# A change to a kernel

A Trainium2 kernel in raw Bass for eight cores. Each change is traced through the code before it is run; then its result is given, and at the end why.

## The inputs

From the reference program:

~~~python
D_MODEL = 1024
BATCH = 8
SEQ = 2048
DEPTH = 1
D_MIX = 2 * D_MODEL
D_A = D_MIX // 2
D_B = D_MIX - D_A
A_GROUPS = 8
A_GROUP_DIM = D_A // A_GROUPS
A_CHUNK = 128
B_HEADS = 4
B_DK = D_B // 2 // B_HEADS
B_DV = D_B // B_HEADS
B_GATE_RANK = 16
B_GATE_TAU = 16.0
B_CHUNK = 64
D_IN = 3 * D_A + 2 * B_HEADS * B_DK + 2 * D_B + B_GATE_RANK
EPS = 1e-6
def setup_inputs(seed: int = 0) -> dict:
    key = jax.random.key(seed)
    ks = jax.random.split(key, 13)
    f32 = jnp.float32
    nrm = lambda k, shp, sc: jax.random.normal(k, shp, f32) * sc
    return {
        "x": jax.random.normal(ks[0], (BATCH, SEQ, D_MODEL), f32),
        "pre_norm_g": 1.0 + nrm(ks[1], (DEPTH, D_MODEL), 0.02),
        "w_in": nrm(ks[2], (DEPTH, D_MODEL, D_IN), D_MODEL ** -0.5),
        "w_a2": nrm(ks[3], (DEPTH, B_GATE_RANK, B_HEADS * B_DK), B_GATE_RANK ** -0.5),
        "b_a2": nrm(ks[4], (DEPTH, B_HEADS * B_DK), 0.1),
        "a_ln_g": 1.0 + nrm(ks[5], (DEPTH, D_A), 0.02),
        "a_ln_b": nrm(ks[6], (DEPTH, D_A), 0.02),
        "a_w_s": nrm(ks[7], (DEPTH, A_GROUPS, A_CHUNK, A_CHUNK), A_CHUNK ** -0.5),
        "a_b_s": 1.0 + nrm(ks[8], (DEPTH, A_GROUPS, A_CHUNK), 0.02),
        "b_norm_g": 1.0 + nrm(ks[9], (DEPTH, D_B), 0.02),
        "w_out": nrm(ks[10], (DEPTH, D_MIX, D_MODEL), D_MIX ** -0.5),
        "post_norm_g": 1.0 + nrm(ks[11], (DEPTH, D_MODEL), 0.02),
    }
~~~

## The kernel

This version passes the check below.

~~~python
import math
import numpy as np
import concourse.bass as bass
import concourse.mybir as mybir
from concourse.bass_utils import run_bass_kernel_spmd
F32 = mybir.dt.float32
BF16 = mybir.dt.bfloat16
AF = mybir.ActivationFunctionType
ALU = mybir.AluOpType
D = 1024
SEQ = 2048
NT = SEQ // 128
D_IN = 6160
EPS = 1e-6
C_AU, C_AV, C_AG, C_Q, C_K, C_V, C_BG, C_LR = 0, 1024, 2048, 3072, 3584, 4096, 5120, 6144
WBLOCKS = [("lr", C_LR, 16), ("v0", C_V, 512), ("q", C_Q, 512), ("k", C_K, 512), ("v1", C_V + 512, 512),
           ("bg0", C_BG, 512), ("bg1", C_BG + 512, 512), ("av0", C_AV, 512), ("av1", C_AV + 512, 512),
           ("au0", C_AU, 512), ("au1", C_AU + 512, 512), ("ag0", C_AG, 512), ("ag1", C_AG + 512, 512)]
G = 4
K_ID, K_TRIL, K_END = 0, 128, 256
def host_consts():
    c = np.zeros((128, K_END), np.float32)
    c[:, K_ID:K_ID + 128] = np.eye(128, dtype=np.float32)
    j = np.arange(128)[:, None]
    i = np.arange(128)[None, :]
    c[:, K_TRIL:K_TRIL + 128] = (j <= i).astype(np.float32)
    return c
def relayout_w_in(w):
    w3 = w.reshape(8, 128, D_IN).transpose(1, 0, 2)
    parts = [w3[:, :, c0:c0 + n].reshape(128, 8 * n) for (k, c0, n) in WBLOCKS]
    return np.ascontiguousarray(np.concatenate(parts, axis=1))
def relayout_w_out(w):
    return np.ascontiguousarray(w.reshape(16, 128, 2, 512).transpose(1, 2, 0, 3)).reshape(128, 16 * D)
NB = 6
def list_of_uses(ntiles):
    uses = []
    uses += [("hT", 0), ("lr", 0), ("hT", 1), ("gl", 0), ("lr", 1), ("hT", 2), ("v0", 0), ("gl", 1), ("lr", 2), ("v0", 1), ("hT", 3),
             ("gl", 2), ("lr", 3), ("v0", 2), ("gl", 3), ("v0", 3)]
    uses += [("q", 0), ("q", 1), ("q", 2), ("q", 3), ("k", 0), ("k", 1), ("kdT", 0), ("sc", 0), ("k", 2), ("v1", 0), ("kdT", 1), ("sc", 1),
             ("k", 3), ("v1", 1), ("kdT", 2), ("sc", 2), ("v1", 2), ("kdT", 3), ("sc", 3), ("v1", 3)]
    for t in range(G):
        uses += [("bg0", t), ("bg1", t)]
        uses += [("Q", t - 1)] if t in (1, 2) else []
        uses += [("boT", t - 1)] if t else []
        uses += [("kv0", t), ("kv1", t)]
    uses += [("av0", 0), ("av1", 0), ("boT", G - 1), ("au0", 0), ("au1", 0)]
    for t in range(1, G):
        uses += [("av0", t), ("av1", t), ("sp0", t - 1), ("sp1", t - 1), ("ag0", t - 1), ("ag1", t - 1), ("au0", t), ("au1", t)]
    uses += [("sp0", G - 1), ("sp1", G - 1), ("hT", G), ("ag0", G - 1), ("ag1", G - 1), ("lr", G), ("gl", G)]
    for t in range(G, ntiles):
        more = t + 1 < ntiles
        uses += [("v0", t), ("v1", t), ("av0", t), ("av1", t)]
        uses += [("boT", t - 1)] if t > G else []
        uses += [("hT", t + 1)] if more else []
        uses += [("q", t), ("k", t), ("au0", t), ("au1", t)]
        uses += [("lr", t + 1)] if more else []
        uses += [("kdT", t), ("sc", t), ("sp0", t), ("sp1", t), ("bg0", t), ("bg1", t), ("kv0", t), ("kv1", t), ("ag0", t), ("ag1", t)]
        uses += [("gl", t + 1)] if more else []
    return uses + [("boT", ntiles - 1)]
def build_nc(ntiles=NT):
    nc = bass.Bass("TRN2", target_bir_lowering=False, dynamic_dma_scratch_size=4096)
    seq = ntiles * 128
    x = nc.dram_tensor("x", [seq, D], F32, kind="ExternalInput").ap()
    pre_g = nc.dram_tensor("pre_g", [128, 8], F32, kind="ExternalInput").ap()
    w_in = nc.dram_tensor("w_in", [128, 8 * D_IN], F32, kind="ExternalInput").ap()
    w_a2 = nc.dram_tensor("w_a2", [16, 512], F32, kind="ExternalInput").ap()
    b_a2 = nc.dram_tensor("b_a2", [1, 512], F32, kind="ExternalInput").ap()
    ln_g = nc.dram_tensor("ln_g", [128, 8], F32, kind="ExternalInput").ap()
    ln_b = nc.dram_tensor("ln_b", [1, D], F32, kind="ExternalInput").ap()
    w_s = nc.dram_tensor("w_s", [128, 1024], F32, kind="ExternalInput").ap()
    b_s = nc.dram_tensor("b_s", [1, 1024], F32, kind="ExternalInput").ap()
    bn_g = nc.dram_tensor("bn_g", [128, 8], F32, kind="ExternalInput").ap()
    w_out = nc.dram_tensor("w_out", [128, 16 * D], F32, kind="ExternalInput").ap()
    post_g = nc.dram_tensor("post_g", [1, D], F32, kind="ExternalInput").ap()
    consts = nc.dram_tensor("consts", [128, K_END], F32, kind="ExternalInput").ap()
    out = nc.dram_tensor("out", [seq, D], F32, kind="ExternalOutput").ap()
    LNS = math.log(128.0 ** -0.5)
    TAU = 1.0 / 16
    sb = nc.alloc_sbuf_tensor
    flat = lambda a: a[:, :, :].rearrange("p h t -> p (h t)")
    heads = lambda a: a.rearrange("p (h t) -> p h t", h=4)
    wi = {k: sb("wi_" + k, [128, 8, n], BF16) for (k, c0, n) in WBLOCKS}
    wreg = sb("wreg", [128, 8192], F32)
    wo = wreg[:, :].bitcast(BF16).rearrange("p (a c n) -> p a c n", a=2, c=16)
    cst = sb("cst", [128, K_END], F32)
    identb = sb("identb", [128, 128], BF16)
    wTb = sb("wTb", [128, 8, 128], BF16)
    Qsb = sb("Qsb", [128, 8, 128], F32)
    pgB = sb("pgB", [128, D], F32)
    gt = sb("gt", [128, 8], F32)
    bng = sb("bng", [128, 8], F32)
    lng = sb("lng", [128, 8], F32)
    wa2x = sb("wa2x", [32, 512], BF16)
    mhalf = sb("mhalf", [128, 4], F32)
    lns_t = sb("lns_t", [128, 1], F32)
    keep = sb("keep", [128, 4, 128], F32)
    xn = sb("xn", [128, D], F32)
    NX = 2
    xr = [sb(f"xr{i}", [128, D], F32) for i in range(NX)]
    hb = sb("hb", [128, D], BF16)
    hTs = [sb(f"hT{i}", [128, 8, 128], BF16) for i in range(G)]
    usg = sb("usg", [128, 2048], F32)
    uT = usg[:, 0:1024].rearrange("p (g t) -> p g t", g=8)
    sgT = usg[:, 1024:2048].rearrange("p (g t) -> p g t", g=8)
    vg = sb("vg", [128, D], F32)
    bo = sb("bo", [128, D], BF16)
    sgB = sb("sgB", [128, D], F32)
    vb = sb("vb", [128, D], BF16)
    lrx = sb("lrx", [32, 128], BF16)
    cs = sb("cs", [128, 512], F32)
    edk = sb("edk", [128, 3072], F32)
    EX = sb("EX", [128, G + 1, 4, 2], F32)
    qeT = sb("qeT", [128, 512], BF16)
    qfT = sb("qfT", [128, 256], BF16)
    keT = sb("keT", [128, 4, 128], BF16)
    kdT = sb("kdT", [128, 4, 128], BF16)
    kd = sb("kd", [128, 512], BF16)
    scT = sb("scT", [128, 512], BF16)
    St = sb("St", [128, 4, 256], F32)
    Sb = sb("Sb", [128, 4, 256], BF16)
    boT = sb("boT", [128, 8, 128], BF16)
    aoT = sb("aoT", [128, 8, 128], BF16)
    t2 = sb("t2", [128, D], F32)
    stx = sb("stx", [128, 4, 3], F32)
    stat = sb("stat", [128, 40], F32)
    bnst = sb("bnst", [128, 12], F32)
    pb = [nc.alloc_psum_tensor(f"pb{i}", [128, 512], F32) for i in range(NB)]
    po = nc.alloc_psum_tensor("po", [128, 1024], F32)
    words = lambda home, a, n: home[:, a:a + n]
    half = lambda home, a, n: home[:, a:a + n // 2].bitcast(BF16)
    X_HOME = (2048, 3072, 7168, 6144)
    xn_ = [words(wreg, X_HOME[t], 1024) if t < G else xn[:, :] for t in range(ntiles)]
    cs_ = [heads(words(wreg, 512 * t, 512) if t < G else cs[:, :]) for t in range(ntiles)]
    vb_ = [half(wreg, 2048 + 512 * t, 1024) if t < G else vb[:, :] for t in range(ntiles)]
    qeT_ = [heads(half(wreg, 4096 + 256 * t, 512) if t < G else qeT[:, :]) for t in range(ntiles)]
    scT_ = [heads(half(wreg, 5120 + 256 * t, 512) if t < G else scT[:, :]) for t in range(ntiles)]
    kd_ = [half(wreg, 6144 + 256 * t, 512) if t < G else kd[:, :] for t in range(ntiles)]
    qfT_ = [heads(half(wreg, 7168 + 128 * t, 256) if t < G else qfT[:, :]) for t in range(ntiles)]
    odd = lambda t: t < G and t % 2 == 1
    Eq_ = [heads(t2[:, 0:768] if odd(t) else edk[:, 0:768]) for t in range(ntiles)]
    Ek_ = [heads(sgB[:, :] if odd(t) else edk[:, 768:1792]) for t in range(ntiles)]
    dc_ = [heads(usg[:, 0:1280] if odd(t) else edk[:, 1792:3072]) for t in range(ntiles)]
    groups = lambda a: a.rearrange("p (g t) -> p g t", g=8)
    boT_ = [groups(half(edk, 512 * t, 1024)) if t < G - 1 else boT[:, :, :] for t in range(ntiles)]
    aoT_ = [groups(half(edk, 1536 + 512 * t, 1024)) if t < G - 1 else aoT[:, :, :] for t in range(ntiles)]
    EX_ = [EX[:, min(t, G)] for t in range(ntiles)]
    squares = (sgB[:, :], vb[:, :], flat(boT), flat(aoT))
    sq_ = [squares[t] if t < G else hb[:, :] for t in range(ntiles)]
    hb_ = [bo if t in (1, 3) else hb for t in range(ntiles)]
    vn = bo
    t1 = t2[:, :].rearrange("p (g t) -> p g t", g=8)
    wTf = uT
    lnbB = sgT
    te, ve, se, ge, sy = nc.tensor, nc.vector, nc.scalar, nc.gpsimd, nc.sync
    sem = nc.alloc_semaphore
    full = [sem(f"full_{i}") for i in range(NB)]
    ld_cst, ld_wT, ld_lnb, ld_bs = sem("ld_cst"), sem("ld_wT"), sem("ld_lnb"), sem("ld_bs")
    ld_gt, ld_bng, ld_lng, ld_pgB = sem("ld_gt"), sem("ld_bng"), sem("ld_lng"), sem("ld_pgB")
    ld_wa2, ld_ba2 = sem("ld_wa2"), sem("ld_ba2")
    ld_x = [sem(f"ld_x{i}") for i in range(G)]
    ld_xn = sem("ld_xn")
    ld_xr = [sem(f"ld_xr{i}") for i in range(NX)]
    st_out = [sem(f"st_out{i}") for i in range(NX)]
    ld_w = {k: sem("ld_w_" + k) for (k, c0, n) in WBLOCKS}
    ld_wo = [sem(f"ld_wo{i}") for i in range(2)]
    s_zero, s_cast, s_wTf, s_Q = sem("zeroed"), sem("casts"), sem("wT_masked"), sem("Q_halves")
    s_ssx, s_msx, s_rx, s_hb, s_hT = sem("ssx"), sem("msx"), sem("rx"), sem("hb"), sem("hT")
    s_lrx, s_eg, s_sp, s_cs, s_dc = sem("lrx"), sem("exp_gate"), sem("softplus"), sem("decay_sum"), sem("decay_diff")
    s_Eq, s_Ek, s_EX = sem("Eq"), sem("Ek"), sem("EX")
    s_v = [sem(f"v_half{i}") for i in range(2)]
    s_qe, s_ke, s_kdT, s_kd, s_sc = sem("qeT_qfT"), sem("keT"), sem("kdT"), sem("kd"), sem("scT")
    s_Sb, s_St = sem("Sb"), sem("St_heads")
    s_vg, s_bns, s_mv, s_lve = sem("v_gelu_halves"), sem("bn_stats"), sem("bn_mv"), sem("ln_var_eps")
    s_lr, s_nmr, s_vn = sem("ln_rstd"), sem("ln_shift"), sem("vn")
    s_u, s_sgB, s_sgT = sem("u_halves"), sem("sgB_halves"), sem("sgT_halves")
    s_t1, s_u1, s_ao = sem("t1_halves"), sem("u_t1"), sem("aoT")
    s_o, s_sso, s_mso, s_ro, s_bo, s_boT = sem("o_psum"), sem("sso"), sem("mso"), sem("ro"), sem("bo"), sem("boT")
    s_y, s_ssy, s_msy, s_ry, s_yn, s_out = sem("y_psum"), sem("ssy"), sem("msy"), sem("ry"), sem("yn"), sem("out_tile")
    uses = list_of_uses(ntiles)
    number = {u: n for n, u in enumerate(uses)}
    claimed = [0]
    def read_by(what, t):
        return {"Q": (s_Q, t + 1), "hT": (s_hT, t + 1), "lr": (s_lrx, t + 1), "gl": (s_eg, t + 1),
                "v0": (s_v[0], t + 1), "v1": (s_v[1], t + 1), "boT": (s_boT, t + 1),
                "av0": (s_vg, 2 * t + 1), "av1": (s_vg, 2 * t + 2), "q": (s_qe, t + 1), "k": (s_kdT, t + 1),
                "au0": (s_u, 2 * t + 1), "au1": (s_u, 2 * t + 2), "kdT": (s_kd, t + 1), "sc": (s_sc, t + 1),
                "sp0": (s_t1, 2 * t + 1), "sp1": (s_t1, 2 * t + 2), "bg0": (s_sgB, 2 * t + 1), "bg1": (s_sgB, 2 * t + 2),
                "kv0": (s_St, 4 * t + 2), "kv1": (s_St, 4 * t + 4), "ag0": (s_sgT, 2 * t + 1), "ag1": (s_sgT, 2 * t + 2)}[what]
    def claim(what, t):
        n = number[what, t]
        assert n == claimed[0], (what, t)
        claimed[0] += 1
        if n >= NB:
            signal, count = read_by(*uses[n - NB])
            te.wait_ge(signal, count)
        return pb[n % NB]
    def done(what, t):
        return full[number[what, t] % NB]
    def filled(engine, what, t):
        n = number[what, t]
        engine.wait_ge(full[n % NB], n // NB + 1)
        return pb[n % NB]
    def wait_x(engine, t):
        if t < G:
            engine.wait_ge(ld_x[t], 16)
        else:
            engine.wait_ge(ld_xn, 16 * (t - G + 1))
    def sp_program():
        def load_xn(t):
            if t > G:
                sy.wait_ge(s_hb, t)
            sy.dma_start(out=xn_[t], in_=x[t * 128:(t + 1) * 128, :]).then_inc(ld_x[t] if t < G else ld_xn, 16)
        def load_xr(t):
            if t >= NX:
                sy.wait_ge(st_out[t % NX], 16 * (t // NX))
            sy.dma_start(out=xr[t % NX][:, :], in_=x[t * 128:(t + 1) * 128, :]).then_inc(ld_xr[t % NX], 16)
        def store(t):
            sy.wait_ge(s_out, t + 1)
            sy.dma_start(out=out[t * 128:(t + 1) * 128, :], in_=xr[t % NX][:, :]).then_inc(st_out[t % NX], 16)
        load_xn(0)
        sy.dma_start(out=cst[:, :], in_=consts[:, :]).then_inc(ld_cst, 16)
        load_xn(1)
        sy.dma_start(out=gt[:, :], in_=pre_g[:, :]).then_inc(ld_gt, 16)
        load_xn(2)
        load_xn(3)
        sy.dma_start(out=vg[0:16, 0:512], in_=w_a2[:, :]).then_inc(ld_wa2, 16)
        sy.dma_start(out=vg[16:17, 0:512], in_=b_a2[:, :]).then_inc(ld_ba2, 16)
        sy.dma_start(out=bng[:, :], in_=bn_g[:, :]).then_inc(ld_bng, 16)
        sy.dma_start(out=lng[:, :], in_=ln_g[:, :]).then_inc(ld_lng, 16)
        sy.wait_ge(ld_w["v1"], 16)
        sy.wait_ge(s_Ek, G)
        sy.dma_start(out=flat(wTf), in_=w_s[:, :]).then_inc(ld_wT, 16)
        sy.dma_start(out=flat(lnbB), in_=ln_b.partition_broadcast(128)).then_inc(ld_lnb, 16)
        sy.dma_start(out=flat(Qsb), in_=b_s.partition_broadcast(128)).then_inc(ld_bs, 16)
        load_xn(G)
        sy.dma_start(out=pgB[:, :], in_=post_g.partition_broadcast(128)).then_inc(ld_pgB, 16)
        for t in range(NX):
            load_xr(t)
        load_xn(G + 1)
        for t in range(ntiles):
            store(t)
            if t + NX < ntiles:
                load_xr(t + NX)
            if t >= G - 2 and t + 4 < ntiles:
                load_xn(t + 4)
        for i in range(NX):
            sy.wait_ge(st_out[i], 16 * len(range(i, ntiles, NX)))
    def pe_program():
        def transposed_h(t):
            ptb = claim("hT", t)[:, :].bitcast(BF16).rearrange("p (c t) -> p c t", c=8)
            te.wait_ge(s_hb, t + 1)
            for c in range(8):
                ins = te.transpose(out=ptb[:, c, :], in_=hb_[t][:, c * 128:(c + 1) * 128], identity=identb[:, :])
            ins.then_inc(done("hT", t), 1)
        def by_token(what, t):
            hT = hTs[t % G]
            if t == 0:
                te.wait_ge(ld_w[what], 16)
            pt = claim(what, t)
            for c in range(8):
                ins = te.matmul(pt[:, :], lhsT=hT[:, c, :], rhs=wi[what][:, c, :], start=(c == 0), stop=(c == 7))
            ins.then_inc(done(what, t), 1)
        def by_feature(what, t):
            hT = hTs[t % G]
            if t == 0:
                te.wait_ge(ld_w[what], 16)
            pt = claim(what, t)
            for j in range(4):
                for c in range(8):
                    ins = te.matmul(pt[:, j * 128:(j + 1) * 128], lhsT=wi[what][:, c, j * 128:(j + 1) * 128],
                                    rhs=hT[:, c, :], start=(c == 0), stop=(c == 7))
            ins.then_inc(done(what, t), 1)
        def low_rank(t):
            hT = hTs[t % G]
            te.wait_ge(s_hT, t + 1)
            if t == 0:
                te.wait_ge(ld_w["lr"], 16)
            plr = claim("lr", t)
            for c in range(8):
                ins = te.matmul(plr[0:16, 0:128], lhsT=wi["lr"][:, c, :], rhs=hT[:, c, :], start=(c == 0), stop=(c == 7))
            ins.then_inc(done("lr", t), 1)
        def gate(t):
            pgl = claim("gl", t)
            te.wait_ge(s_lrx, t + 1)
            for h in range(4):
                ins = te.matmul(pgl[:, h * 128:(h + 1) * 128], lhsT=wa2x[0:17, h * 128:(h + 1) * 128], rhs=lrx[0:17, :], start=True, stop=True)
            ins.then_inc(done("gl", t), 1)
        def keys_and_scores(t):
            pktb = claim("kdT", t)[:, :].bitcast(BF16)
            te.wait_ge(s_kdT, t + 1)
            for h in range(4):
                ins = te.transpose(out=pktb[:, h * 128:(h + 1) * 128], in_=kdT[:, h, :], identity=identb[:, :])
            ins.then_inc(done("kdT", t), 1)
            psc = claim("sc", t)
            for h in range(4):
                te.matmul(psc[0:64, h * 128:(h + 1) * 128], lhsT=keT[:, h, 0:64], rhs=qeT_[t][:, h, :], start=True, stop=True)
            for h in range(4):
                ins = te.matmul(psc[64:128, h * 128 + 64:(h + 1) * 128], lhsT=keT[:, h, 64:128], rhs=qfT_[t][:, h, :], start=True, stop=True)
            ins.then_inc(done("sc", t), 1)
        def spatial(t):
            te.wait_ge(s_vn, t + 1)
            for i in range(2):
                pt = claim(f"sp{i}", t)
                for j in range(4):
                    g = 4 * i + j
                    ins = te.matmul(pt[:, j * 128:(j + 1) * 128], lhsT=vn[:, g * 128:(g + 1) * 128], rhs=wTb[:, g, :], start=True, stop=True)
                ins.then_inc(done(f"sp{i}", t), 1)
        def attend(t):
            te.wait_ge(s_sc, t + 1)
            te.wait_ge(s_v[0], t + 1)
            te.wait_ge(s_v[1], t + 1)
            if t >= G:
                te.wait_ge(s_yn, t)
            elif t > 0:
                te.wait_ge(s_bo, t)
            for h in range(4):
                hc = slice(h * 256, (h + 1) * 256)
                te.matmul(po[:, hc], lhsT=scT_[t][:, h, :], rhs=vb_[t][:, hc], start=(h % 2 == 0), stop=False, skip_group_check=True)
            te.wait_ge(s_Sb, t + 1)
            for h in range(4):
                ins = te.matmul(po[:, h * 256:(h + 1) * 256], lhsT=qeT_[t][:, h, :], rhs=Sb[:, h, :], start=False, stop=True, skip_group_check=True)
            ins.then_inc(s_o, 1)
            te.wait_ge(s_kd, t + 1)
            for i in range(2):
                pkv = claim(f"kv{i}", t)
                for h in (2 * i, 2 * i + 1):
                    ins = te.matmul(pkv[:, (h % 2) * 256:(h % 2 + 1) * 256], lhsT=kd_[t][:, h * 128:(h + 1) * 128],
                                    rhs=vb_[t][:, h * 256:(h + 1) * 256], start=True, stop=True)
                ins.then_inc(done(f"kv{i}", t), 1)
        def transposed_bo(t):
            pbtb = claim("boT", t)[:, :].bitcast(BF16).rearrange("p (c t) -> p c t", c=8)
            te.wait_ge(s_bo, t + 1)
            for c in range(8):
                ins = te.transpose(out=pbtb[:, c, :], in_=bo[:, c * 128:(c + 1) * 128], identity=identb[:, :])
            ins.then_inc(done("boT", t), 1)
        def output(t):
            if 0 < t < G:
                te.wait_ge(s_yn, t)
            te.wait_ge(s_ao, t + 1)
            for hh in range(2):
                if t == 0:
                    te.wait_ge(ld_wo[hh], 16)
                for fc in range(16):
                    if hh == 0 and fc == 8:
                        te.wait_ge(s_boT, max(t + 1, G))
                    lh = aoT_[t][:, fc, :] if fc < 8 else boT_[t][:, fc - 8, :]
                    ins = te.matmul(po[:, hh * 512:(hh + 1) * 512], lhsT=lh, rhs=wo[:, hh, fc, :], start=(fc == 0), stop=(fc == 15))
            ins.then_inc(s_y, 1)
        def constant_part(i):
            if i == 0:
                te.wait_ge(s_wTf, 1)
                te.wait_ge(ld_lnb, 16)
            pt = claim("Q", i)
            for j in range(4):
                g = 4 * i + j
                ins = te.matmul(pt[:, j * 128:(j + 1) * 128], lhsT=lnbB[:, g, :], rhs=wTf[:, g, :], start=True, stop=True)
            ins.then_inc(done("Q", i), 1)
        te.wait_ge(s_cast, 1)
        te.wait_ge(s_zero, 2)
        transposed_h(0)
        low_rank(0)
        transposed_h(1)
        te.wait_ge(s_cast, 2)
        gate(0)
        low_rank(1)
        transposed_h(2)
        by_token("v0", 0)
        gate(1)
        low_rank(2)
        by_token("v0", 1)
        transposed_h(3)
        gate(2)
        low_rank(3)
        by_token("v0", 2)
        gate(3)
        by_token("v0", 3)
        for t in range(G):
            by_feature("q", t)
        by_feature("k", 0)
        by_feature("k", 1)
        keys_and_scores(0)
        by_feature("k", 2)
        by_token("v1", 0)
        keys_and_scores(1)
        by_feature("k", 3)
        by_token("v1", 1)
        keys_and_scores(2)
        by_token("v1", 2)
        keys_and_scores(3)
        by_token("v1", 3)
        for t in range(G):
            by_token("bg0", t)
            by_token("bg1", t)
            if t in (1, 2):
                constant_part(t - 1)
            if t > 0:
                transposed_bo(t - 1)
            attend(t)
        by_token("av0", 0)
        by_token("av1", 0)
        transposed_bo(G - 1)
        by_feature("au0", 0)
        by_feature("au1", 0)
        for t in range(1, G):
            by_token("av0", t)
            by_token("av1", t)
            spatial(t - 1)
            by_feature("ag0", t - 1)
            by_feature("ag1", t - 1)
            by_feature("au0", t)
            by_feature("au1", t)
        output(0)
        spatial(G - 1)
        transposed_h(G)
        by_feature("ag0", G - 1)
        by_feature("ag1", G - 1)
        low_rank(G)
        output(1)
        gate(G)
        for t in range(G, ntiles):
            more = t + 1 < ntiles
            by_token("v0", t)
            by_token("v1", t)
            if t == G:
                output(2)
            by_token("av0", t)
            by_token("av1", t)
            if t > G:
                transposed_bo(t - 1)
            output(t - 1)
            if more:
                transposed_h(t + 1)
            by_feature("q", t)
            by_feature("k", t)
            by_feature("au0", t)
            by_feature("au1", t)
            if more:
                low_rank(t + 1)
            keys_and_scores(t)
            spatial(t)
            by_token("bg0", t)
            by_token("bg1", t)
            attend(t)
            by_feature("ag0", t)
            by_feature("ag1", t)
            if more:
                gate(t + 1)
        transposed_bo(ntiles - 1)
        output(ntiles - 1)
    def act_program():
        def square_x(t):
            wait_x(se, t)
            se.activation(out=sq_[t], in_=xn_[t], func=AF.Square, accum_out=stx[:, t % 4, 0:1]).then_inc(s_ssx, 1)
        def copy_lr(t):
            plr = filled(se, "lr", t)
            se.copy(out=lrx[0:16, :], in_=plr[0:16, 0:128]).then_inc(s_lrx, 1)
        def log_decay(t):
            pgl = filled(se, "gl", t)
            se.activation(out=flat(cs_[t]), in_=pgl[:, :], func=AF.Exp, scale=-1.0).then_inc(s_eg, 1)
            se.wait_ge(s_eg, t + 1)
            se.activation(out=flat(cs_[t]), in_=flat(cs_[t]), func=AF.Ln, bias=1.0).then_inc(s_sp, 1)
        def decays_q(t):
            se.wait_ge(s_dc, t + 1)
            if 2 <= t < G:
                se.wait_ge(s_qe, t - 1)
            se.activation(out=Eq_[t], in_=dc_[t][:, :, 0:192], func=AF.Exp, scale=-TAU, bias=lns_t[:, 0:1]).then_inc(s_Eq, 1)
        def decays_k(t):
            if 2 <= t < G:
                se.wait_ge(s_kdT, t - 1)
            se.activation(out=Ek_[t], in_=dc_[t][:, :, 64:320], func=AF.Exp, scale=TAU).then_inc(s_Ek, 1)
            if t > G:
                se.wait_ge(s_St, 4 * t)
            se.activation(out=EX_[t], in_=cs_[t][:, :, 31::96], func=AF.Exp, scale=-TAU).then_inc(s_EX, 1)
        def copy_v(hh, t):
            pt = filled(se, f"v{hh}", t)
            se.copy(out=vb_[t][:, hh * 512:(hh + 1) * 512], in_=pt[:, :]).then_inc(s_v[hh], 1)
        def gelu_v(t):
            for hh in range(2):
                pt = filled(se, f"av{hh}", t)
                if hh == 0 and 0 < t <= G:
                    se.wait_ge(s_vn, t)
                se.activation(out=vg[:, hh * 512:(hh + 1) * 512], in_=pt[:, :], func=AF.Gelu).then_inc(s_vg, 1)
        def norm_v(t):
            se.wait_ge(s_vg, 2 * t + 2)
            se.wait_ge(s_lr, t + 1)
            se.wait_ge(s_nmr, t + 1)
            se.activation(out=vn[:, :], in_=vg[:, :], func=AF.Identity, scale=stat[:, 11:12], bias=stat[:, 12:13]).then_inc(s_vn, 1)
        def gelu_u(t):
            for hh in range(2):
                pt = filled(se, f"au{hh}", t)
                if hh == 0 and t > 0:
                    se.wait_ge(s_ao, t)
                se.activation(out=uT[:, hh * 4:(hh + 1) * 4, :].rearrange("p g t -> p (g t)"), in_=pt[:, :], func=AF.Gelu).then_inc(s_u, 1)
        def silu_b(t):
            for hh in range(2):
                pt = filled(se, f"bg{hh}", t)
                if hh == 0 and t > 0:
                    se.wait_ge(s_bo, t)
                se.activation(out=sgB[:, hh * 512:(hh + 1) * 512], in_=pt[:, :], func=AF.Silu).then_inc(s_sgB, 1)
        def square_o(t):
            se.wait_ge(s_o, t + 1)
            if 0 < t < G:
                se.wait_ge(s_boT, t)
            for h in range(4):
                ins = se.activation(out=bo[:, h * 256:(h + 1) * 256], in_=po[:, h * 256:(h + 1) * 256], func=AF.Square, accum_out=stat[:, 16 + h:17 + h])
            ins.then_inc(s_sso, 1)
        def silu_a(t):
            for hh in range(2):
                pt = filled(se, f"ag{hh}", t)
                se.activation(out=sgT[:, hh * 4:(hh + 1) * 4, :].rearrange("p g t -> p (g t)"), in_=pt[:, :], func=AF.Silu).then_inc(s_sgT, 1)
        def square_y(t):
            se.wait_ge(s_y, t + 1)
            if t < G:
                se.wait_ge(s_u1, 3 if t == 0 else 4)
                if t > 0:
                    se.wait_ge(s_out, t)
            se.activation(out=t2[:, :], in_=po[:, :], func=AF.Square, accum_out=stat[:, 32:33]).then_inc(s_ssy, 1)
        se.wait_ge(s_zero, 1)
        se.activation(out=stat[:, 39:40], in_=mhalf[:, 0:1], func=AF.Exp)
        for t in range(G):
            square_x(t)
        se.wait_ge(s_zero, 2)
        copy_lr(0)
        log_decay(0)
        copy_lr(1)
        log_decay(1)
        copy_v(0, 0)
        copy_lr(2)
        log_decay(2)
        copy_v(0, 1)
        copy_lr(3)
        log_decay(3)
        copy_v(0, 2)
        decays_q(0)
        decays_k(0)
        copy_v(0, 3)
        decays_q(1)
        decays_k(1)
        decays_q(2)
        decays_q(3)
        decays_k(2)
        decays_k(3)
        se.wait_ge(s_Ek, G)
        for t in range(G):
            copy_v(1, t)
        square_x(G)
        for t in range(G):
            silu_b(t)
            square_o(t)
        gelu_v(0)
        norm_v(0)
        gelu_u(0)
        for t in range(1, G):
            gelu_v(t)
            silu_a(t - 1)
            norm_v(t)
            gelu_u(t)
        square_y(0)
        silu_a(G - 1)
        copy_lr(G)
        square_y(1)
        log_decay(G)
        for t in range(G, ntiles):
            more = t + 1 < ntiles
            copy_v(0, t)
            copy_v(1, t)
            if more:
                square_x(t + 1)
            if t == G:
                square_y(2)
            decays_q(t)
            decays_k(t)
            gelu_v(t)
            norm_v(t)
            square_y(t - 1)
            gelu_u(t)
            if more:
                copy_lr(t + 1)
            silu_b(t)
            square_o(t)
            silu_a(t)
            if more:
                log_decay(t + 1)
        square_y(ntiles - 1)
    def dve_program():
        def mean_x(t):
            ve.wait_ge(s_ssx, t + 1)
            ve.tensor_scalar(out=stx[:, t % 4, 1:2], in0=stx[:, t % 4, 0:1], scalar1=1.0 / D, scalar2=EPS, op0=ALU.mult, op1=ALU.add).then_inc(s_msx, 1)
        def scale_x(t):
            ve.wait_ge(s_rx, t + 1)
            ve.tensor_scalar(out=hb_[t][:, :], in0=xn_[t], scalar1=stx[:, t % 4, 2:3], scalar2=None, op0=ALU.mult).then_inc(s_hb, 1)
        def take_hT(t):
            ptb = filled(ve, "hT", t)[:, :].bitcast(BF16).rearrange("p (c t) -> p c t", c=8)
            ve.tensor_tensor(out=hTs[t % G][:, :, :], in0=ptb, in1=gt[:, :].unsqueeze(2).to_broadcast([128, 8, 128]), op=ALU.mult).then_inc(s_hT, 1)
        def sum_decays(t):
            ve.wait_ge(s_sp, t + 1)
            ve.tensor_tensor_scan(out=flat(cs_[t]), data0=flat(keep), data1=flat(cs_[t]), initial=0.0,
                                  op0=ALU.mult, op1=ALU.add).then_inc(s_cs, 1)
        def take_q(t):
            pq = filled(ve, "q", t)
            ve.wait_ge(s_Eq, t + 1)
            ve.tensor_tensor(out=qeT_[t].rearrange("p h (b t) -> p h b t", b=2), in0=pq[:, :].rearrange("p (h b t) -> p h b t", h=4, b=2),
                             in1=Eq_[t][:, :, 0:128].rearrange("p h (b t) -> p h b t", b=2)[:, :, ::-1, :], op=ALU.mult)
            ve.tensor_tensor(out=qfT_[t], in0=pq[:, :].rearrange("p (h t) -> p h t", h=4)[:, :, 64:128], in1=Eq_[t][:, :, 128:192], op=ALU.mult).then_inc(s_qe, 1)
        def take_k(t):
            pk3 = filled(ve, "k", t)[:, :].rearrange("p (h t) -> p h t", h=4)
            ve.wait_ge(s_Ek, t + 1)
            ve.tensor_tensor(out=keT[:, :, :], in0=pk3, in1=Ek_[t][:, :, 0:128], op=ALU.mult).then_inc(s_ke, 1)
            ve.tensor_tensor(out=kdT[:, :, :], in0=pk3, in1=Ek_[t][:, :, 128:256], op=ALU.mult).then_inc(s_kdT, 1)
        def take_kd(t):
            pktb = filled(ve, "kdT", t)[:, :].bitcast(BF16)
            ve.tensor_copy(out=kd_[t], in_=pktb[:, 0:512]).then_inc(s_kd, 1)
        def take_scores(t):
            psc = filled(ve, "sc", t)[:, :].rearrange("p (h t) -> p h t", h=4)
            ve.tensor_tensor(out=scT_[t][0:64, :, :], in0=psc[0:64, :, :], in1=cst[0:64, K_TRIL:K_TRIL + 128].unsqueeze(1).to_broadcast([64, 4, 128]), op=ALU.mult)
            ve.tensor_tensor(out=scT_[t][64:128, :, 64:128], in0=psc[64:128, :, 64:128],
                             in1=cst[64:128, K_TRIL + 64:K_TRIL + 128].unsqueeze(1).to_broadcast([64, 4, 64]), op=ALU.mult).then_inc(s_sc, 1)
        def update_state(t):
            if t > 0:
                ve.wait_ge(s_St, 4 * t)
            ve.wait_ge(s_Sb, t + 1)
            for h in range(4):
                pkv = filled(ve, f"kv{h // 2}", t)
                ve.scalar_tensor_tensor(out=St[:, h, :], in0=St[:, h, :], scalar=EX_[t][:, h, 1:2], in1=pkv[:, (h % 2) * 256:(h % 2 + 1) * 256],
                                        op0=ALU.mult, op1=ALU.add).then_inc(s_St, 1)
        def normed_o(t):
            ve.wait_ge(s_sso, t + 1)
            ve.tensor_scalar(out=stat[:, 20:24], in0=stat[:, 16:20], scalar1=1.0 / 256, scalar2=EPS, op0=ALU.mult, op1=ALU.add).then_inc(s_mso, 1)
            ve.wait_ge(s_ro, t + 1)
            ve.wait_ge(s_sgB, 2 * t + 2)
            for h in range(4):
                ins = ve.scalar_tensor_tensor(out=bo[:, h * 256:(h + 1) * 256], in0=po[:, h * 256:(h + 1) * 256], scalar=stat[:, 24 + h:25 + h],
                                              in1=sgB[:, h * 256:(h + 1) * 256], op0=ALU.mult, op1=ALU.mult)
            ins.then_inc(s_bo, 1)
        def take_boT(t):
            pbtb = filled(ve, "boT", t)[:, :].bitcast(BF16).rearrange("p (c t) -> p c t", c=8)
            ve.tensor_tensor(out=boT_[t], in0=pbtb, in1=bng[:, :].unsqueeze(2).to_broadcast([128, 8, 128]), op=ALU.mult).then_inc(s_boT, 1)
        def stats_v(t):
            ve.wait_ge(s_vg, 2 * t + 1)
            ve.bn_stats(out=bnst[:, 0:6], in_=vg[:, 0:512])
            ve.wait_ge(s_vg, 2 * t + 2)
            ve.bn_stats(out=bnst[:, 6:12], in_=vg[:, 512:1024]).then_inc(s_bns, 1)
            ve.wait_ge(s_bns, t + 1)
            ve.bn_aggr(out=stat[:, 8:10], in_=bnst[:, :]).then_inc(s_mv, 1)
            ve.wait_ge(s_mv, t + 1)
            ve.tensor_scalar(out=stat[:, 10:11], in0=stat[:, 9:10], scalar1=EPS, scalar2=None, op0=ALU.add).then_inc(s_lve, 1)
            ve.wait_ge(s_lr, t + 1)
            ve.scalar_tensor_tensor(out=stat[:, 12:13], in0=stat[:, 8:9], scalar=-1.0, in1=stat[:, 11:12], op0=ALU.mult, op1=ALU.mult).then_inc(s_nmr, 1)
        def gate_sum(t, outs):
            if outs > 0:
                ve.wait_ge(s_out, outs)
            if 0 < t <= G:
                ve.wait_ge(s_u1, t)
            for i in range(2):
                pt = filled(ve, f"sp{i}", t)
                for j in range(4):
                    g = 4 * i + j
                    ins = ve.scalar_tensor_tensor(out=t1[:, g, :], in0=pt[:, j * 128:(j + 1) * 128], scalar=lng[:, g:g + 1], in1=Qsb[:, g, :],
                                                  op0=ALU.mult, op1=ALU.add)
                ins.then_inc(s_t1, 1)
        def mean_y(t):
            ve.wait_ge(s_ssy, t + 1)
            ve.tensor_scalar(out=stat[:, 33:34], in0=stat[:, 32:33], scalar1=1.0 / D, scalar2=EPS, op0=ALU.mult, op1=ALU.add).then_inc(s_msy, 1)
        def normed_y(t):
            ve.wait_ge(s_ry, t + 1)
            ve.scalar_tensor_tensor(out=t2[:, :], in0=po[:, :], scalar=stat[:, 34:35], in1=pgB[:, :], op0=ALU.mult, op1=ALU.mult).then_inc(s_yn, 1)
        ve.wait_ge(ld_cst, 16)
        ve.tensor_copy(out=identb[:, :], in_=cst[:, K_ID:K_ID + 128]).then_inc(s_cast, 1)
        mean_x(0)
        scale_x(0)
        mean_x(1)
        ve.wait_ge(ld_gt, 16)
        take_hT(0)
        scale_x(1)
        mean_x(2)
        ve.wait_ge(ld_wa2, 16)
        ve.wait_ge(ld_ba2, 16)
        ve.tensor_copy(out=wa2x[0:17, :], in_=vg[0:17, 0:512]).then_inc(s_cast, 1)
        scale_x(2)
        take_hT(1)
        mean_x(3)
        scale_x(3)
        take_hT(2)
        ve.wait_ge(s_zero, 4)
        sum_decays(0)
        take_hT(3)
        for t in range(1, G):
            sum_decays(t)
        take_q(0)
        take_q(1)
        take_q(2)
        take_k(0)
        take_q(3)
        ve.wait_ge(s_zero, 6)
        for t in range(G):
            if t > 0:
                take_k(t)
            take_kd(t)
            take_scores(t)
        mean_x(G)
        scale_x(G)
        ve.wait_ge(ld_bng, 16)
        ve.wait_ge(ld_bs, 16)
        for t in range(G):
            if t in (1, 2):
                i = t - 1
                pt = filled(ve, "Q", i)
                qi = flat(Qsb)[:, i * 512:(i + 1) * 512]
                ve.tensor_tensor(out=qi, in0=pt[:, :], in1=qi, op=ALU.add).then_inc(s_Q, 1)
            if t > 0:
                take_boT(t - 1)
            update_state(t)
            normed_o(t)
        take_boT(G - 1)
        stats_v(0)
        ve.wait_ge(ld_lng, 16)
        for t in range(1, G):
            gate_sum(t - 1, 0)
            stats_v(t)
        ve.wait_ge(ld_pgB, 16)
        mean_y(0)
        normed_y(0)
        gate_sum(G - 1, 1)
        take_hT(G)
        mean_y(1)
        normed_y(1)
        for t in range(G, ntiles):
            more = t + 1 < ntiles
            sum_decays(t)
            if more:
                mean_x(t + 1)
            if t == G:
                mean_y(2)
                normed_y(2)
            else:
                take_boT(t - 1)
            if more:
                scale_x(t + 1)
            stats_v(t)
            if more:
                take_hT(t + 1)
            mean_y(t - 1)
            take_q(t)
            normed_y(t - 1)
            take_k(t)
            take_kd(t)
            take_scores(t)
            gate_sum(t, t)
            update_state(t)
            normed_o(t)
        take_boT(ntiles - 1)
        mean_y(ntiles - 1)
        normed_y(ntiles - 1)
    def pool_program():
        def load_weights(keys):
            for (k, c0, n) in WBLOCKS:
                if k in keys:
                    ge.dma_start(out=wi[k][:, :, :].rearrange("p c n -> p (c n)"), in_=w_in[:, 8 * offset[k]:8 * (offset[k] + n)],
                                 max_dma_last_dim=8192).then_inc(ld_w[k], 16)
        def root_x(t):
            ge.wait_ge(s_msx, t + 1)
            ge.tensor_tensor(out=stx[:, t % 4, 2:3], in0=stx[:, t % 4, 1:2], in1=mhalf[:, 0:1], op=ALU.pow).then_inc(s_rx, 1)
        def decay_differences(t):
            ge.wait_ge(s_cs, t + 1)
            if t == G:
                ge.wait_ge(s_y, G - 1)
            if t > G:
                ge.wait_ge(s_Ek, t)
            elif 2 <= t < G:
                ge.wait_ge(s_Ek, t - 1)
            for (c0, a, b, ref) in ((0, 64, 128, 31), (64, 0, 64, 31), (128, 64, 128, 95), (192, 0, 128, 127)):
                ins = ge.tensor_tensor(out=dc_[t][:, :, c0:c0 + b - a], in0=cs_[t][:, :, a:b], in1=cs_[t][:, :, ref:ref + 1].to_broadcast([128, 4, b - a]), op=ALU.subtract)
            ins.then_inc(s_dc, 1)
        def scaled_state(t):
            ge.wait_ge(s_EX, t + 1)
            if t > 0:
                ge.wait_ge(s_St, 4 * t)
                ge.wait_ge(s_o, t)
            for h in range(4):
                ins = ge.tensor_scalar(out=Sb[:, h, :], in0=St[:, h, :], scalar1=EX_[t][:, h, 0:1], scalar2=1.0, op0=ALU.mult, op1=ALU.mult)
            ins.then_inc(s_Sb, 1)
        def root_v(t):
            ge.wait_ge(s_lve, t + 1)
            ge.tensor_tensor(out=stat[:, 11:12], in0=stat[:, 10:11], in1=mhalf[:, 0:1], op=ALU.pow).then_inc(s_lr, 1)
        def root_o(t):
            ge.wait_ge(s_mso, t + 1)
            ge.tensor_tensor(out=stat[:, 24:28], in0=stat[:, 20:24], in1=mhalf[:, 0:4], op=ALU.pow).then_inc(s_ro, 1)
        def gated_u(t):
            ge.wait_ge(s_u, 2 * t + 2)
            ge.wait_ge(s_t1, 2 * t + 2)
            ge.tensor_tensor(out=uT[:, :, :], in0=uT[:, :, :], in1=t1, op=ALU.mult).then_inc(s_u1, 1)
        def gated_a(t):
            ge.wait_ge(s_u1, t + 1)
            ge.wait_ge(s_sgT, 2 * t + 2)
            ge.tensor_tensor(out=aoT_[t], in0=uT[:, :, :], in1=sgT[:, :, :], op=ALU.mult).then_inc(s_ao, 1)
        def root_y(t):
            ge.wait_ge(s_msy, t + 1)
            ge.tensor_tensor(out=stat[:, 34:35], in0=stat[:, 33:34], in1=mhalf[:, 0:1], op=ALU.pow).then_inc(s_ry, 1)
        def add_y(t):
            ge.wait_ge(s_yn, t + 1)
            ge.wait_ge(ld_xr[t % NX], 16 * (t // NX + 1))
            ge.tensor_tensor(out=xr[t % NX][:, :], in0=xr[t % NX][:, :], in1=t2[:, :], op=ALU.add).then_inc(s_out, 1)
        offset, columns = {}, 0
        for (k, c0, n) in WBLOCKS:
            offset[k] = columns
            columns += n
        ge.memset(mhalf[:, :], -0.5).then_inc(s_zero, 1)
        ge.memset(lns_t[:, :], LNS)
        ge.memset(lrx[:, :], 1.0).then_inc(s_zero, 1)
        ge.memset(keep[:, :, :], 1.0).then_inc(s_zero, 1)
        ge.wait_ge(s_zero, 3)
        ge.memset(keep[:, :, 0:1], 0.0).then_inc(s_zero, 1)
        ge.memset(wreg[:, 5120:6144], 0.0).then_inc(s_zero, 1)
        ge.memset(scT[:, :], 0.0).then_inc(s_zero, 1)
        ge.wait_ge(ld_x[0], 16)
        load_weights(("lr", "v0"))
        root_x(0)
        load_weights(("q",))
        root_x(1)
        root_x(2)
        load_weights(("k",))
        root_x(3)
        load_weights(("v1", "bg0", "bg1"))
        decay_differences(0)
        decay_differences(1)
        load_weights(("av0", "av1", "au0", "au1", "ag0", "ag1"))
        decay_differences(2)
        decay_differences(3)
        ge.memset(St[:, :, :], 0.0).then_inc(s_zero, 1)
        ge.wait_ge(ld_wT, 16)
        tril = cst[:, K_TRIL:K_TRIL + 128].unsqueeze(1).to_broadcast([128, 8, 128])
        ge.tensor_tensor(out=wTb[:, :, :], in0=wTf[:, :, :], in1=tril, op=ALU.mult)
        ge.tensor_tensor(out=wTf[:, :, :], in0=wTf[:, :, :], in1=tril, op=ALU.mult).then_inc(s_wTf, 1)
        root_x(G)
        ge.wait_ge(s_zero, 7)
        scaled_state(0)
        for t in range(G):
            root_o(t)
            if t + 1 < G:
                scaled_state(t + 1)
        ge.wait_ge(s_St, 4 * G)
        for hh in range(2):
            ge.dma_start(out=wo[:, hh, :, :].rearrange("p c n -> p (c n)"), in_=w_out[:, hh * 8192:(hh + 1) * 8192], max_dma_last_dim=8192).then_inc(ld_wo[hh], 16)
        root_v(0)
        for t in range(1, G):
            gated_u(t - 1)
            root_v(t)
            gated_a(t - 1)
        root_y(0)
        add_y(0)
        gated_u(G - 1)
        gated_a(G - 1)
        root_y(1)
        add_y(1)
        for t in range(G, ntiles):
            if t == G:
                root_y(2)
                add_y(2)
            decay_differences(t)
            if t + 1 < ntiles:
                root_x(t + 1)
            scaled_state(t)
            root_v(t)
            root_y(t - 1)
            add_y(t - 1)
            gated_u(t)
            root_o(t)
            gated_a(t)
        root_y(ntiles - 1)
        add_y(ntiles - 1)
    sp_program()
    pe_program()
    act_program()
    dve_program()
    pool_program()
    return nc
_CACHE = {}
def kernel(x, pre_norm_g, w_in, w_a2, b_a2, a_ln_g, a_ln_b, a_w_s, a_b_s, b_norm_g, w_out, post_norm_g):
    f = lambda a: np.ascontiguousarray(np.asarray(a, dtype=np.float32))
    pc = lambda v: np.ascontiguousarray(v.reshape(8, 128).T)
    x = f(x)
    B = x.shape[0]
    if "nc" not in _CACHE:
        _CACHE["nc"] = build_nc()
    nc = _CACHE["nc"]
    shared = dict(
        pre_g=pc(f(pre_norm_g)[0]), w_in=relayout_w_in(f(w_in)[0]), w_a2=f(w_a2)[0], b_a2=f(b_a2)[0].reshape(1, 512),
        ln_g=pc(f(a_ln_g)[0]), ln_b=f(a_ln_b)[0].reshape(1, D), w_s=np.ascontiguousarray(f(a_w_s)[0].transpose(2, 0, 1)).reshape(128, 1024), b_s=f(a_b_s)[0].reshape(1, 1024),
        bn_g=pc(f(b_norm_g)[0]), w_out=relayout_w_out(f(w_out)[0]), post_g=f(post_norm_g)[0].reshape(1, D), consts=host_consts(),
    )
    in_maps = [dict(shared, x=x[i]) for i in range(B)]
    res = run_bass_kernel_spmd(nc, in_maps, core_ids=list(range(B)))
    return np.stack([r["out"] for r in res.results], axis=0).astype(np.float32)
~~~

## The check

Each version is built for the chip and then run in the instruction-level simulator with its race detector on. The run must end, and the outputs must be finite and agree with the reference within bounds. A version can fail by a data race, a semaphore race, a deadlock, NaN or inf, wrong values, a read of memory that it has not written, or a refusal by the build. The simulator fills memory that was never written with NaN and refuses most reads of bytes that still belong to an earlier tile.

## Change 1, to the kernel above

~~~diff
--- before.py
+++ after.py
@@ -50,11 +50,9 @@
     for t in range(G, ntiles):
         more = t + 1 < ntiles
         uses += [("v0", t), ("v1", t), ("av0", t), ("av1", t)]
-        uses += [("boT", t - 1)] if t > G else []
-        uses += [("hT", t + 1)] if more else []
         uses += [("q", t), ("k", t), ("au0", t), ("au1", t)]
         uses += [("lr", t + 1)] if more else []
-        uses += [("kdT", t), ("sc", t), ("sp0", t), ("sp1", t), ("bg0", t), ("bg1", t), ("kv0", t), ("kv1", t), ("ag0", t), ("ag1", t)]
+        uses += [("sc", t), ("sp0", t), ("sp1", t), ("bg0", t), ("bg1", t), ("kv0", t), ("kv1", t), ("ag0", t), ("ag1", t)]
         uses += [("gl", t + 1)] if more else []
     return uses + [("boT", ntiles - 1)]
 def build_nc(ntiles=NT):
@@ -163,6 +161,7 @@
     st_out = [sem(f"st_out{i}") for i in range(NX)]
     ld_w = {k: sem("ld_w_" + k) for (k, c0, n) in WBLOCKS}
     ld_wo = [sem(f"ld_wo{i}") for i in range(2)]
+    ld_hT, ld_boT, ld_kd = sem("hT_transposed"), sem("boT_transposed"), sem("kd_transposed")
     s_zero, s_cast, s_wTf, s_Q = sem("zeroed"), sem("casts"), sem("wT_masked"), sem("Q_halves")
     s_ssx, s_msx, s_rx, s_hb, s_hT = sem("ssx"), sem("msx"), sem("rx"), sem("hb"), sem("hT")
     s_lrx, s_eg, s_sp, s_cs, s_dc = sem("lrx"), sem("exp_gate"), sem("softplus"), sem("decay_sum"), sem("decay_diff")
@@ -237,12 +236,27 @@
         for t in range(NX):
             load_xr(t)
         load_xn(G + 1)
-        for t in range(ntiles):
+        for t in range(2):
             store(t)
-            if t + NX < ntiles:
-                load_xr(t + NX)
-            if t >= G - 2 and t + 4 < ntiles:
-                load_xn(t + 4)
+            load_xr(t + NX)
+        for t in range(G, ntiles):
+            if t > G:
+                sy.wait_ge(s_bo, t)
+                sy.dma_start_transpose(out=boT_[t - 1], in_=bo[:, :]).then_inc(ld_boT, 16)
+            if t + 1 < ntiles:
+                sy.wait_ge(s_hb, t + 2)
+                sy.dma_start_transpose(out=hTs[(t + 1) % G][:, :, :], in_=hb[:, :]).then_inc(ld_hT, 16)
+            if t + 2 < ntiles:
+                load_xn(t + 2)
+            if t == G:
+                store(2)
+                load_xr(4)
+            sy.wait_ge(s_kdT, t + 1)
+            sy.dma_start_transpose(out=kd[:, :].rearrange("p (h d) -> p h d", h=4), in_=flat(kdT)).then_inc(ld_kd, 16)
+            store(t - 1)
+            if t + 1 < ntiles:
+                load_xr(t + 1)
+        store(ntiles - 1)
         for i in range(NX):
             sy.wait_ge(st_out[i], 16 * len(range(i, ntiles, NX)))
     def pe_program():
@@ -286,11 +300,12 @@
                 ins = te.matmul(pgl[:, h * 128:(h + 1) * 128], lhsT=wa2x[0:17, h * 128:(h + 1) * 128], rhs=lrx[0:17, :], start=True, stop=True)
             ins.then_inc(done("gl", t), 1)
         def keys_and_scores(t):
-            pktb = claim("kdT", t)[:, :].bitcast(BF16)
             te.wait_ge(s_kdT, t + 1)
-            for h in range(4):
-                ins = te.transpose(out=pktb[:, h * 128:(h + 1) * 128], in_=kdT[:, h, :], identity=identb[:, :])
-            ins.then_inc(done("kdT", t), 1)
+            if t < G:
+                pktb = claim("kdT", t)[:, :].bitcast(BF16)
+                for h in range(4):
+                    ins = te.transpose(out=pktb[:, h * 128:(h + 1) * 128], in_=kdT[:, h, :], identity=identb[:, :])
+                ins.then_inc(done("kdT", t), 1)
             psc = claim("sc", t)
             for h in range(4):
                 te.matmul(psc[0:64, h * 128:(h + 1) * 128], lhsT=keT[:, h, 0:64], rhs=qeT_[t][:, h, :], start=True, stop=True)
@@ -320,7 +335,10 @@
             for h in range(4):
                 ins = te.matmul(po[:, h * 256:(h + 1) * 256], lhsT=qeT_[t][:, h, :], rhs=Sb[:, h, :], start=False, stop=True, skip_group_check=True)
             ins.then_inc(s_o, 1)
-            te.wait_ge(s_kd, t + 1)
+            if t < G:
+                te.wait_ge(s_kd, t + 1)
+            else:
+                te.wait_ge(ld_kd, 16 * (t - G + 1))
             for i in range(2):
                 pkv = claim(f"kv{i}", t)
                 for h in (2 * i, 2 * i + 1):
@@ -425,11 +443,7 @@
                 output(2)
             by_token("av0", t)
             by_token("av1", t)
-            if t > G:
-                transposed_bo(t - 1)
             output(t - 1)
-            if more:
-                transposed_h(t + 1)
             by_feature("q", t)
             by_feature("k", t)
             by_feature("au0", t)
@@ -590,7 +604,11 @@
             ve.wait_ge(s_rx, t + 1)
             ve.tensor_scalar(out=hb_[t][:, :], in0=xn_[t], scalar1=stx[:, t % 4, 2:3], scalar2=None, op0=ALU.mult).then_inc(s_hb, 1)
         def take_hT(t):
-            ptb = filled(ve, "hT", t)[:, :].bitcast(BF16).rearrange("p (c t) -> p c t", c=8)
+            if t <= G:
+                ptb = filled(ve, "hT", t)[:, :].bitcast(BF16).rearrange("p (c t) -> p c t", c=8)
+            else:
+                ve.wait_ge(ld_hT, 16 * (t - G))
+                ptb = hTs[t % G][:, :, :]
             ve.tensor_tensor(out=hTs[t % G][:, :, :], in0=ptb, in1=gt[:, :].unsqueeze(2).to_broadcast([128, 8, 128]), op=ALU.mult).then_inc(s_hT, 1)
         def sum_decays(t):
             ve.wait_ge(s_sp, t + 1)
@@ -633,7 +651,11 @@
                                               in1=sgB[:, h * 256:(h + 1) * 256], op0=ALU.mult, op1=ALU.mult)
             ins.then_inc(s_bo, 1)
         def take_boT(t):
-            pbtb = filled(ve, "boT", t)[:, :].bitcast(BF16).rearrange("p (c t) -> p c t", c=8)
+            if G <= t < ntiles - 1:
+                ve.wait_ge(ld_boT, 16 * (t - G + 1))
+                pbtb = boT_[t]
+            else:
+                pbtb = filled(ve, "boT", t)[:, :].bitcast(BF16).rearrange("p (c t) -> p c t", c=8)
             ve.tensor_tensor(out=boT_[t], in0=pbtb, in1=bng[:, :].unsqueeze(2).to_broadcast([128, 8, 128]), op=ALU.mult).then_inc(s_boT, 1)
         def stats_v(t):
             ve.wait_ge(s_vg, 2 * t + 1)
@@ -743,7 +765,6 @@
             take_q(t)
             normed_y(t - 1)
             take_k(t)
-            take_kd(t)
             take_scores(t)
             gate_sum(t, t)
             update_state(t)
~~~

### Trace

1. The hunks in order, without judgement.
 - `list_of_uses`: for t ≥ G it drops ("boT", t-1), ("hT", t+1) and ("kdT", t) from the bank ring of six.
 - New semaphores `ld_hT`, `ld_boT`, `ld_kd`.
 - SP loop: stores 0 and 1 first. Then, for each t ≥ G, up to three `dma_start_transpose` calls (`bo`→`boT`, `hb`→`hTs[(t+1)%G]`, `kdT`→`kd`) and rearranged `load_xn`, `store`, `load_xr`.
 - `keys_and_scores`: PE transposes of `kdT` only for t < G.
 - `attend`: waits `ld_kd` instead of `s_kd` for t ≥ G.
 - PE main loop: `transposed_bo(t - 1)` and `transposed_h(t + 1)` removed.
 - `take_hT` and `take_boT`: wait on the DMA and scale in place in SBUF.
 - DVE loop: `take_kd(t)` removed.

2. Ring order. For t = 5 the list gives v0, v1, av0, av1, q, k, au0, au1, lr(6), sc, sp0, sp1, bg0, bg1, kv0, kv1, ag0, ag1, gl(6). PE claims v0, v1, av0, av1, has no claim in `output(4)`, then q, k, au0, au1, lr, sc and so on. They agree. The last `boT` (15) is still claimed at the tail, and `take_boT(15)` takes the `filled` branch because 15 is not below `ntiles - 1`. Reader counts for `kdT` use `s_kd` only for t < 4, where `take_kd` still runs. The ring closes.

3. SP progress: can it deadlock?
 - Before the loop: store(0), load_xr(2), store(1), load_xr(3), so `add_y(2)` and `add_y(3)` have their residual tiles.
 - t = 4: waits `s_hb` ≥ 6 (`scale_x(5)`, whose x tile came from load_xn(5)), issues hT(5), load_xn(6), store(2), load_xr(4), waits `s_kdT` ≥ 5, issues kd, store(3), load_xr(5).
 - t = 5: `s_bo` ≥ 5, boT(4), `s_hb` ≥ 7, load_xn(7), `s_kdT` ≥ 6, kd, store(4), load_xr(6).
 - t = 15: boT(14), kd(15), store(14), then store(15).
 - store(t-1) needs `add_y(t-1)`, which Pool reaches before `gated_u(t)` and without any later SP entry. No cycle is found, and every tile is loaded and stored once.

4. Semaphore counts. hT(t+1) makes `ld_hT` 16·(t+1-G), which is what `take_hT(t+1)` waits for. The next hT DMA needs `s_hb` ≥ t+3, which DVE raises only after that wait. Likewise `s_bo` ≥ t+1 follows `take_boT(t-1)`, and `take_k(t+1)` follows `attend(t)` on PE, which waited for `ld_kd`. Increments never overlap an unmet wait on the same semaphore.

5. Transpose legality. All three are issued from SP, are 2-byte, write SBUF, and form one stream. The Trainium skill (DMA page) demands serialising transposes only across streams, and says ordinary DMAs beside one need nothing. The layouts out[p, c, t] from in[t, c·128+p], and kd[t, h, d] from kdT[d, h·128+t], are the natural ones. The three-dimensional destination's exact acceptance by the builder is not printed.

6. Overwrites by the new DMAs.
 - `hTs[(t+1)%4]` was last read for tile t-3. `scale_x(t+1)` on DVE follows `take_boT(t-1)`, hence `s_bo` ≥ t, hence `attend(t-1)`, long past tile t-3. At t = 4 it follows `normed_y(2)`, hence `output(2)`, after `ag1` of tile 1.
 - `boT`: `s_bo` ≥ t implies `attend(t-1)`, which PE issues after `output(t-2)`.
 - `kd`: `take_k(t)` needs k(t), issued after `attend(t-1)`.
 These destinations are safe.

7. Sources of the new DMAs. `square_x(t+2)` writes `hb` after `copy_v(0, t+1)`, whose matmul follows `low_rank(t+1)` with `s_hT` ≥ t+2, after `ld_hT`. `norm_v(t)` writes `bo` (as `vn`) after `s_nmr` from `stats_v(t)`, which follows `take_boT(t-1)` and its `ld_boT` wait. `kdT` is rewritten only after `attend(t)`. All three close.

8. Waits removed with the blocks. `transposed_h` held `te.wait_ge(s_hb, t + 1)`; its data use moved to SP. `transposed_bo(t - 1)` held `te.wait_ge(s_bo, t)` on PE, just before `output(t - 1)`. Did that wait also guard something else? `s_bo` rises when `normed_o` has finished, and `normed_o(t-1)` reads `in0=po[:, h * 256:(h + 1) * 256]`. `output(t-1)` writes `po[:, hh * 512:(hh + 1) * 512]`. So it was also the guard of `po`.

9. What now orders `output(4)` at t = 5 after `normed_o(4)`?
 - In `output`, `if 0 < t < G: te.wait_ge(s_yn, t)` is skipped for t = 4.
 - `te.wait_ge(s_ao, 5)` comes from Pool's `gated_a(4)`. Pool did `gated_u(4)`, `root_o(4)`, `gated_a(4)`. `root_o(4)` waits `s_mso`, raised by the first instruction of `normed_o(4)`, and itself raises the `s_ro` that the reads of `po` await. Hence `s_ao` can rise before or during those reads. `s_sgT` comes from ACT's `silu_a(4)`, after `square_o(4)`, also not after the DVE reads.
 - The `s_boT` wait, which does imply `s_bo`, sits at `hh == 0 and fc == 8`. The matmuls fc = 0 to 7 of hh = 0 precede it, and fc = 0 has `start=True`, overwriting columns 0:512.

10. Claims on PE since `attend(4)`, each with the use six back: gl(5) waits for bg0 (`s_sgB`), v0(5) for bg1 (`s_sgB`), v1(5) for kv0 (`s_St` ≥ 18), av0(5) for kv1 (`s_St` ≥ 20), av1(5) for ag0 (`s_sgT`). `s_St` comes from `update_state(4)`, which DVE issues before `normed_o(4)`. gate(5) waits `s_lrx`, from ACT's `copy_lr(5)`, before `silu_b(4)`. None implies `s_bo` ≥ 5.

11. So PE writes the first bank of `po` while DVE's head 0 and head 1 reads of that bank are unordered with it. It repeats for t = 5 to 15. The tail is different: `transposed_bo(15)` still waits `s_bo` before `output(15)`. The Trainium skill (PSUM page) says concurrent access by two engines to one bank and quadrant is a collision. The six claimed blocks between probably delay PE past the reads, but that is timing, not an order.

12. Forecast. The ring, counts, SP order and new buffers hold. The lost `s_bo` wait leaves `po` unguarded between `normed_o(t-1)` and the first eight matmuls of `output(t-1)`, first at tile 4, on every schedule unordered. A data race is expected; a builder refusal of the transpose shape is a lesser possibility.

Verdict before the run: it fails with a data race (chance of passing: 8 in 100).

### Result

The version failed with a data race.

~~~text
PsumBankConflict: PSUM bank conflict (core 0): PE WRITE(po) and the earlier DVE READ(po) both use PSUM bank 6, partitions 0-31, and nothing orders them: the earlier instruction is DVE instruction #181 and engine PE is only synchronized with DVE instructions through #179.
Prior Instruction I-6940 : DVE TensorScalarPtr out=[dt.bfloat16@bo_set+256:[[1024, 128], [1, 256]]] in=[dt.float32@po_set+256:[[1024, 128], [1, 256]], dt.float32@stat_set+25:[[40, 128], [1, 1]], dt.float32@sgB_set+256:[[1024, 128], [1, 256]]] op0=AluOpType.mult reverse0=False op1=AluOpType.mult reverse1=False apply_transpose=False is_tensor_scalar_addr=False is_scalar_tensor_tensor=True is_tensor_tensor_scan=False negate_second_output=False 
Current Instruction I-2084 :  PE Matmult out=[dt.float32@po_set:[[1024, 128], [1, 512]]] in=[dt.bfloat16@wreg_set:[[16384, 128], [1, 512]], dt.bfloat16@aoT_set:[[1024, 128], [1, 128]]] start_tensor_calc=True stop_tensor_calc=False tile_size=(128, 128) tile_position=(0, 0) 
~~~

## Trying a fix

Steps 8 to 11 found it. PE's `Matmult` with `start_tensor_calc=True` opens `output(t)` on `po`; DVE #181 is the head 1 read in `normed_o`. PE's knowledge through #179 fits step 9's `s_mso`, `s_ao` chain. A repair must supply `s_bo` at t + 1 before the first matmul.

~~~diff
--- before.py
+++ after.py
@@ -355,4 +355,6 @@
             if 0 < t < G:
                 te.wait_ge(s_yn, t)
+            if t >= G:
+                te.wait_ge(s_bo, t + 1)
             te.wait_ge(s_ao, t + 1)
             for hh in range(2):
~~~

`s_bo` rises on the last head of `normed_o(t)`, so both banks of `po` are read before `output(t)` writes either. `normed_o(t)` needs nothing from `output(t)`, so no cycle arises; at tile 15 the wait merely repeats one. No count or buffer changes. The remaining risk is a fault hidden until now, chiefly the element order of the three-dimensional transpose destinations, which would give wrong values. The other orders recount as closed. Chance of passing: 82 in 100.

The patched version passed the check.

The run confirms that `s_bo` orders `output(t)` after `normed_o(t)`, and that the transposes give right values in the simulator; the patched version was not run on a chip. It cures the fault and keeps the change whole. It gives up any overlap of the first eight matmuls with those reads, as the kernel before the change did. Waiting on `s_bo` itself is not the only repair: the wait for `s_boT`, moved ahead of the first matmul, would also give the order for t ≥ G, since `take_boT(t)` follows `normed_o(t)`.

## Why change 1 failed

The rule comes from the message and from the Trainium skill's PSUM page: two engines may not be in one bank and quadrant together, so PE may write `po` only after `normed_o` has read it. Before the change, `te.wait_ge(s_bo, t + 1)` in `transposed_bo`, which stood directly before `output(t - 1)`, kept that order. A chip has the same missing order; an overlap there raises an error and gives wrong data.

The trace in hindsight. The forecast was right, by the real cause. Steps 8 and 9 decided it. Step 10 rightly rules out the ring claims it lists. One count is false: step 11 speaks of six claimed blocks between `attend(4)` and `output(4)`, but PE claims seven there, ag0(4), ag1(4), gl(5), v0(5), v1(5), av0(5) and av1(5). Step 10 leaves out the first two; they wait for sp0(4) and sp1(4) through `s_t1`, which `gate_sum(4)` raises before `normed_o(4)`, so its conclusion stands. Step 11's delay of PE is a guess about timing and carries no weight. Step 5 left the builder's acceptance of the transpose shapes open; the failing version was built and simulated, which settles it, and the passing run bears out the layouts for the simulator. The deadlock question of step 3 and the overwrite questions of steps 6 and 7 are settled for the simulator by the patched version, whose added lines touch none of those buffers.

To carry over. When a block is removed from an engine's queue, list each wait in it and check which later instructions on that engine relied on it, here a PSUM write into `po` that followed a transpose of another buffer.
